# A change to a kernel

A Trainium2 kernel in raw Bass. Each change is traced through the code before it is run; then its result is given, and at the end why.

## The inputs

From the reference program:

~~~python
D_MODEL = 1024
BATCH = 1
SEQ = 512
DEPTH = 1
GRID_W = 64
PLE_DIM = 256
ATT_HEADS = 8
ATT_KV_HEADS = 2
HEAD_DIM = 128
Q_BLOCK = 128
ROPE_THETA = 10000.0
DN_HEADS = 8
DN_DK = 128
DN_DV = 128
CONV_K = 5
CHUNK = 64
EPS = 1e-6
ATT_W = ATT_HEADS * HEAD_DIM
KV_W = ATT_KV_HEADS * HEAD_DIM
DN_KW = DN_HEADS * DN_DK
DN_VW = DN_HEADS * DN_DV
IN_SIZES = (ATT_W, KV_W, KV_W, ATT_W,
            DN_KW, DN_KW, DN_VW, 2 * DN_HEADS, 2 * DN_HEADS, DN_VW,
            D_MODEL, D_MODEL)
IN_W = ATT_W + 2 * KV_W + ATT_W + 2 * DN_KW + DN_VW + 4 * DN_HEADS + DN_VW + 2 * D_MODEL
CTX_LEN = 256
GLA_HEADS = 4
GLA_DK = 64
GLA_DV = 128
GLA_WIDTH = GLA_HEADS * GLA_DV
GATE_RANK = 16
GATE_NORMALIZER = 16.0
POOL_WINDOWS = (2, 4, 8, 16)
POOL_GROUP = 128
POOL_WIDTH = POOL_GROUP * len(POOL_WINDOWS)
MIX_WIDTH = GLA_WIDTH + POOL_WIDTH
Q_COLS = GLA_HEADS * GLA_DK
K_COLS = GLA_HEADS * GLA_DK
V_COLS = GLA_WIDTH
G_COLS = GLA_WIDTH
A_COLS = 2 * GATE_RANK
OFF_K = Q_COLS
def setup_inputs(seed=0):
    out = dict(first_inputs(seed))
    for name, value in second_inputs(seed + 1).items():
        if name != "x":
            out[name + "_2"] = value
    return out
def setup_inputs(seed=0):
    import zlib
    import numpy as np
    out = dict(_drawn_inputs(seed))
    spreads = {}
    factors = {'q_norm': 7.639,
     'k_norm': 8.0,
     'ple_norm': 3.0,
     'norm1_g_2': 3.633,
     'b_decay_2': 3.991,
     'gla_norm_g_2': 23.201,
     'pool_scale_2': 15.747,
     'dn_norm': 5.037,
     'norm_post': 3.817,
     'norm2_g_2': 8.0}
    for name, (base, spread) in spreads.items():
        noise = np.random.default_rng([zlib.crc32(name.encode()), seed]).standard_normal(out[name].shape)
        drawn = base * np.exp(spread * noise) if base else spread * noise
        out[name] = __import__('jax').numpy.asarray(drawn.astype(out[name].dtype))
    for name, factor in factors.items():
        out[name] = (out[name] * factor).astype(out[name].dtype)
    return out
~~~

## The kernel

This version passes the check below. Parts that the changes do not touch are left out, as marked.

~~~python
import itertools
from contextlib import ExitStack
import numpy as np
import concourse.bass as bass
from concourse import mybir
F32 = mybir.dt.float32
U32 = mybir.dt.uint32
ALU = mybir.AluOpType
ACT = mybir.ActivationFunctionType
AXX = mybir.AxisListType.X
P = 128
SEQ, DM = 512, 1024
NT = SEQ // P
KC = DM // P
# ... lines 15 to 106 left out
def weight_order():
# ... lines 108 to 140 left out
    stream("plep", "w_ple_proj", 0, DM)
# ... lines 142 to 175 left out
        self.i, self.per, self.at = None, {}, None
# ... lines 177 to 207 left out
        self.at = (dict(self.raised), dict(self.followed))
# ... lines 209 to 211 left out
        for table, before in ((self.raised, self.at[0]), (self.followed, self.at[1])):
# ... lines 213 to 217 left out
def build(nc, a, out, dumps):
    ctx = ExitStack()
    with ctx:
# ... lines 221 to 245 left out
        ss = small[:, 0:64]
# ... lines 247 to 259 left out
        gtrow = sb("gtrow", DM)
        ARENA = 44100
        arena = sb("arena", ARENA)
        top = [0]
        def at(off, *shape):
            n = int(np.prod(shape))
            assert off + n <= ARENA, (off, n)
            top[0] = off + n
            v = arena[:, off:off + n]
            if len(shape) == 1:
                return v
            names = "abcde"[:len(shape)]
            return v.rearrange(f"p ({' '.join(names)}) -> p {' '.join(names)}",
                               **{k: s for k, s in zip(names[1:], shape[1:])})
        K = 256
        hT = at(0, KC, SEQ)
        mixT = at(16 * K, KC, SEQ)
        B = 32 * K
# ... lines 278 to 291 left out
        top[0] = B + 76 * K
# ... lines 293 to 296 left out
        jA = at(top[0], DM)
# ... lines 298 to 323 left out
        top[0] = D + 16 * K
# ... lines 325 to 358 left out
        mo = at(B + 16 * K, NT, DM)
        x1 = at(B + 32 * K, NT, DM)
        x1T = at(0, KC, SEQ)
        pinT = at(B + 48 * K, 2, SEQ)
        sg = at(B + 64 * K, NT, DM)
        et = at(B, NT, DM)
        hcT = at(16 * K, KC, CTX)
        ctxt = at(B + 56 * K, NTC, DM)
        rowv = at(B + 80 * K, DM)
        rowv2 = at(top[0], DM)
        tmpB = at(top[0], 2, SEQ)
        junk = at(top[0], DM)
        xn = at(B + 16 * K, NT, DM)
        h2T = at(0, KC, SEQ)
        q2T = at(B, 2, SEQ)
        k2T = at(B + 4 * K, 2, SEQ)
        g2T = at(B + 8 * K, H2, SEQ)
        catT = at(B + 16 * K, KC, SEQ)
        k2 = at(B + 48 * K, NT + NTC, 256)
        v2 = at(top[0], NT + NTC, 512)
        p2 = at(top[0], NT, 512)
        a2T = at(top[0], SEQ + CTX)
        wdec = at(top[0], 512)
        bdec = at(top[0], 512)
        wpool = at(top[0], len(WINDOWS), P)
        la_at = top[0] = top[0] + DM
        la = at(top[0], NT + NTC, 512)
        G = top[0]
        pm = at(G, 2, NT, SEQ)
        pmT = at(top[0], 2, SEQ)
        top[0] = G + 2048
        kst_at = top[0]
        kst = at(top[0], NT + NTC, 512)
        sq4 = at(top[0], H2, SEQ)
        top[0] -= H2 * SEQ
        eb = at(top[0], 2, SEQ)
        enb = at(top[0], 2, SEQ)
        dec2 = at(top[0], 2, 2, 12)
        swork = at(top[0], 2, 2, 2, P)
        qb = at(0, 2, 2, SEQ)
        kb = at(8 * K, 2, 2, SEQ)
        sprev = at(16 * K, 2, 2, 8, P)
        wo23 = [at(la_at, KC, WC), at(kst_at, KC, WC)]
        scm01, scm23 = at(G, 4, SEQ), at(B + 66 * K, 4, SEQ)
        scm = [scm01[:, n] for n in range(4)] + [scm23[:, n] for n in range(4)]
        term_c = [at(B + (16 + 4 * n) * K, 4, HALF_T) for n in range(4)]
        part_c = [at(147 * K, 4, WC), at(151 * K, 4, WC), at(115 * K, 4, WC)]
        held_c = [at(119 * K + n * SEQ, 2, HALF_T) for n in range(4)]
        wa2 = at(155 * K, KC, 32)
        q2tok = at(24 * K, NT, WC)
        zab = at(24 * K, 4, 512)
        rr = zab[:, 0]
        zabs = [zab[:, n] for n in range(4)] + [at(B + 16 * K, 2, 512)[:, n] for n in range(2)]
        x3 = x1
        x3n = at(B, NT, DM)
        h3T = h2T
        rowf = at(B + 16 * K, DM)
        rowg = at(B + 20 * K, DM)
        xg = at(B + 24 * K, 2, DM)
        lg = at(16 * K, NT, 4 + NE)
        rgrp = at(top[0], 3, NT, NG)
        rexp = at(top[0], NT, NE)
        rin = at(top[0], NT, EPG)
        rhot = at(top[0], 2, NT, EPG)
        rtmp = at(top[0], NT, EPG)
        rcol = at(top[0], 8, NT)
        rplace = at(top[0], NT, 2, NE)
        rthr = at(top[0], ROUNDS - 1)
        rpast = at(top[0], 2 * NT, ROUNDS - 1)
        rround = at(top[0], 2 * NT, ROUNDS)
        rfirst = at(top[0], NT, 2)
        rplaced = at(top[0], 2 * NT, CAP)
        rtok = at(top[0], NT, 2, NE)
        before_t = at(top[0], NT + 1, NE)
        assert top[0] <= 24 * K
        lshift = at(ARENA - NG - NE, NG + NE)
        xe = at(24 * K, 2, KC, P)
        yb = at(0, 2, DM)
        sil = at(8 * K, 2, DE)
        hid = at(10 * K, 2, DE)
        hidT = at(12 * K, 2, 2, P)
        win01 = at(B + 48 * K, 2, KC, 2 * DE)
        wout01 = at(top[0], 2, 2, DM)
        lexp = at(top[0], NT, NG + 1)
        pick = at(top[0], NT, 2, NE)
        picked = at(top[0], NT, NE)
        ewt = at(top[0], NT, 2)
        slot_f = at(top[0], NT, 2)
        tmax = at(top[0], 16)
        turns_u = at(top[0], 2).bitcast(U32)
        index = at(top[0], ROUNDS * NP + 4).bitcast(U32)
        y_index = at(top[0], ROUNDS * NP).bitcast(U32)
# ... lines 451 to 457 stand in the diff
        win = [win01[:, 0], win01[:, 1], wslot01[:, :, :].rearrange("p a (c n) -> p (a c) n", n=2 * DE),
               at(Y, KC, 2 * DE), at(B, KC, 2 * DE), at(B + 32 * K, KC, 2 * DE)]
        top[0] = Y + KC * 2 * DE
        wout = [wout01[:, 0], wout01[:, 1], at(top[0], 2, DM), at(top[0], 2, DM)]
        assert top[0] <= after_ygat
        top[0] = after_ygat
        row_f = at(top[0], ROUNDS * NP)
        row_k = at(top[0], ROUNDS * NP)
        tround = at(top[0], NT, 2)
        wout += [at(top[0], 2, DM), at(16 * K, 2, DM)]
        dummy = const[:, 0:DM]
        wout_early = {(0, 0): gtrow[:, :], (0, 1): const[:, C_HEAD:C_HEAD + DM]}
        def wout_home(n, x, c):
            if n == RING and (x, c) in wout_early:
                return wout_early[x, c]
            return wout[2 * (n % RING) + x][:, c, :]
        rkept = at(14 * K, NT, 2, CAP)
        mask_t = at(14 * K, NT, P)
        mask = arow.rearrange("p a n -> p (a n)").rearrange("p (t x n) -> p t x n", t=NT, x=2)
        last_wt = picked.rearrange("p t n -> p (t n)")[:, 0:4 * NT].rearrange("p (t k x) -> p t k x", t=NT, k=2)
        last_in = picked.rearrange("p t n -> p (t n)")[:, 4 * NT:6 * NT].rearrange("p (t k) -> p t k", k=2)
        READ = (1, 2, 0, 3)
        END = (1, 2, 0, 3)
        FOLDED = (0,)
        MASKED = (1, 2, 3, 0)
        def end_banks(t):
            return (psv, psv, pss, pss)[t][:, 2 * (t % 2):2 * (t % 2) + 2, :]
        def scratch(name, *shape):
            return nc.dram_tensor(name, list(shape), F32, kind="Internal").ap()
        xn_dram = scratch("xn_dram", SEQ + 1, DM)
        mix_dram = scratch("mix_dram", P * KC * SEQ)
        y_dram = scratch("y_dram", 2 * SEQ + 1, DM)
        x3_dram = scratch("x3_dram", SEQ, DM)
        gs_dram = scratch("gs_dram", 2, DM)
        psv = ctx.enter_context(nc.psum_tensor("psv", [P, 4, 512], F32))
        pss = ctx.enter_context(nc.psum_tensor("pss", [P, 4, 512], F32))
        names = """chain_v chain_s chain_p phase full_v free_v full_s free_s ld_const ld_vecs ld_rope
            ld_res ld_p ld_ctx ld_small ld_rowf ld_wrt silu_z xn_ready hT_ready
            rs_in rs_out atok_ready rope_ready qkT_ready negmax_ready probs_ready probsn_ready pT_ready
            oT_ready oz_ready ga_ready ga_step gg_ready gG_ready conv_ready silu_ready
            half_ready row_ready sq_ready on_ready dz_ready mixT_ready sums_ready
            x1_ready x1T_ready x2_ready mod_ready h2_ready hc_ready mT_ready
            k2_ready a2_ready absz_ready lz_ready la_ready bexp_ready qb_ready kexp_ready kst_ready
            sprev_ready sc_ready o2_ready sq2_ready rt2_ready cat_ready x3_raw x3_ready h3_ready lg_ready
            lexp_ready ld_out half_win win_used wout_used ld_gs yb_ready hidT_ready sil_ready hid_ready out_ready picked_ready icol_ready rows_saved first_ready
            table_ready index_ready xg_k0 xg_k1 xe_ready st_y0 st_y1
            turns_ready sil_used zeroed dbp_ready mask_turned mask_kept last_ready""".split()
        s = {n: sem(n) for n in names}
        for n in """mix_kept kk_ready bx_ready be_ready bn_ready bsub_ready rhs_ready ex_ready e_ready cc_ready z_ready
                tte_ready tt_ready vb_ready r_ready vn_ready kdec_ready st_ready o_ready at_pre at_ready sum_ready qs_ready tap_ready rk_in rk_out bt_ready
                part_ready term_ready mid_ready held_ready add_ready raw_ready corner_ready gate_ready term_q_ready""".split():
            s[n] = sem(n)
        for k in range(5):
            s["ld_w", k] = sem(f"ld_w{k}")
        for k in range(4):
            s["ld_tile", k] = sem(f"ld_tile{k}")
        for k in range(2):
            s["ld_pm", k] = sem(f"ld_pm{k}")
        for k in range(RING):
            s["ld_win", k] = sem(f"ld_win{k}")
            s["ld_wout", k] = sem(f"ld_wout{k}")
        weights = []
        blocks, slot_group = weight_order()
        n_wide = 0
        for key, name, col, n in blocks:
            if n == 32:
                weights.append((key, a["w_db"].rearrange("p (c n) -> p c n", n=n), KC, n))
                continue
            kc = KC * WC // n
            weights.append((key, a["w_blocks"][n_wide].rearrange("p (c n) -> p c n", n=n), kc, n))
            n_wide += 1
        wo23_src = [a["w_blocks"][n_wide + b].rearrange("p (c n) -> p c n", n=WC) for b in range(2)]
        slot_of, before, turn_of, last = [], [], [], {}
        for end, many in slot_group:
            start = len(slot_of)
            for n in range(start, end):
                own = sum(weights[i][0] == "plep" for i in range(start, n))
                k = 4 if weights[n][0] == "plep" else (n - start - own) % many
                slot_of.append(k)
                before.append(last.get(k, (-1, 0))[0])
# ... lines 538 to 639 left out
        S_NORM = 255
# ... lines 641 to 680 left out
        def _(pe):
# ... lines 682 to 771 left out
            def turn_chunks(v):
# ... lines 773 to 776 left out
                m.then_inc(s["full_s"], 1)
# ... lines 778 to 781 left out
            def ada_rows():
# ... lines 783 to 788 left out
                m.then_inc(s["full_s"], 1)
                used("s", ("ada", ada[0]), ("ada", ada[0] + 1))
                ada[0] += 2
            def ada_turn():
# ... lines 793 to 797 left out
                m.then_inc(s["full_s"], 1)
# ... lines 799 to 806 left out
            m.then_inc(s["full_s"], 1)
# ... lines 808 to 811 left out
            m.then_inc(s["full_s"], 1)
# ... lines 813 to 826 left out
            strips(bank("s"), w, hT, SEQ).then_inc(s["full_s"], 1)
# ... lines 828 to 849 left out
            for what, i in steps:
                h, t = divmod(i, NT)
                if what == "scores":
                    mm(bank("s"), qkT[:, h, t * P:(t + 1) * P], qkT[:, NH + h // (NH // NKV), :], start=True,
                       stop=True).then_inc(s["full_s"], 1)
# ... lines 855 to 861 left out
                elif what == "head":
                    L.need(s["pT_ready"], NT)
                    kv = 1280 + (i // (NH // NKV)) * HD
                    product(bank("s"), [(atok[:, k, kv:kv + HD], pT[:, i % 2, k, :]) for k in range(NT)])\
                        .then_inc(s["full_s"], 1)
# ... lines 867 to 892 left out
            def off_first(n):
# ... lines 894 to 902 left out
                m.then_inc(s["full_s"], 1)
            def off_second(n):
# ... lines 905 to 911 left out
                m.then_inc(s["full_s"], 1)
# ... lines 913 to 920 left out
            def new_values(n, hg):
# ... lines 922 to 931 left out
                m.then_inc(s["full_s"], 1)
# ... lines 933 to 951 left out
            for j in range(24 + 2):
# ... lines 953 to 971 left out
                if 0 <= i < 16:
# ... lines 973 to 977 left out
                    m.then_inc(s["full_s"], 1)
# ... lines 979 to 985 left out
                if j in KK_AT:
                    pe.wait_ge(s["silu_ready"], NH)
                    for q in KK_AT[j]:
# ... lines 989 to 993 left out
                        m.then_inc(s["full_s"], 1)
# ... lines 995 to 1095 left out
            for g in range(4 + 1):
# ... lines 1097 to 1102 left out
                if g >= 1:
                    L.need(s["mT_ready"])
                    o = bank("s")
                    mm(o, wpool[:, g - 1, :], pmT[:, (g - 1) % 2, :], start=True, stop=True)\
                        .then_inc(s["full_s"], 1)
# ... lines 1108 to 1110 left out
            for d in range(2):
                for m2 in range(2):
# ... lines 1113 to 1116 left out
                    m.then_inc(s["full_s"], 1)
# ... lines 1118 to 1120 left out
                    m.then_inc(s["full_s"], 1)
            for t in range(NT + NTC):
# ... lines 1123 to 1126 left out
                m.then_inc(s["full_s"], 1)
            def gate_row(c0):
# ... lines 1129 to 1132 left out
                m.then_inc(s["full_s"], 1)
            L.need(s["kst_ready"], NT + NTC)
            L.need(s["k2_ready"])
            for n in range(12):
                if n in (3, 5):
                    gate_row(0 if n == 3 else 4)
                if n == 9:
                    pe.wait_ge(s["ld_wrt"], 32)
                    o = bank("s")
                    product(o[:, 0:NG + NE], [(mod[:, 24 + c, 0:1].broadcast_to([P, P]), wrt[:, c, :])
                                              for c in range(KC)]).then_inc(s["full_s"], 1)
# ... lines 1144 to 1166 left out
            for m2 in range(2):
# ... lines 1168 to 1179 left out
                for hh in range(2):
                    m[hh].then_inc(s["full_s"], 1)
# ... lines 1182 to 1193 left out
            def turn_x3(t):
                L.need(s["x3_raw"])
                turn_features(x3[:, t, :])
# ... lines 1197 to 1200 left out
            m.then_inc(s["full_s"], 1)
            first = [bank("v") for _ in range(4)]
            for b in range(4):
                for c in range(4, KC):
                    mm(first[b][:, 0:WC], catT[:, c, 0:P], wo2[b][:, c, :], start=(c == 4), stop=False)
                if b == 1:
                    L.need(s["o2_ready"])
                    assert jobs["s"] == S_NORM, jobs["s"]
                    for h in range(H2):
                        hq = slice(h * 32, (h + 1) * 32)
                        mm(bank("s"), fold[hq, 0:1].broadcast_to([32, P]), rr[hq, :], start=True, stop=True)\
                            .then_inc(s["full_s"], 1)
# ... lines 1213 to 1251 left out
            for c0 in (0, 4):
# ... lines 1253 to 1256 left out
                m.then_inc(s["full_s"], 1)
# ... lines 1258 to 1265 left out
            m.then_inc(s["full_s"], 1)
# ... lines 1267 to 1270 left out
            def first_half(o, k, w, freed, second_half_ready, before):
# ... lines 1272 to 1281 left out
                m.then_inc(s["full_s"], 1)
            def turn_hid(o, k, before):
# ... lines 1284 to 1287 left out
                m.then_inc(s["full_s"], 1)
# ... lines 1289 to 1300 left out
            with pe.Fori(0, rounds) as r:
# ... lines 1302 to 1312 left out
                def turn_pair(n):
                    k = n % 2
                    pe.wait_ge(s[f"xg_k{k}"], r * (HALF * 16) + 16 * (n // 2 + 1))
# ... lines 1316 to 1368 left out
            for t in MASKED:
# ... lines 1370 to 1373 left out
                if t in FOLDED:
                    for n, rows_ in enumerate((x3[:, t, :], ygat[:, 0, t, :], ygat[:, 1, t, :])):
# ... lines 1376 to 1383 left out
        def _(sp):
            issued = [0]
            def load(dst, src, name):
                sp.dma_start(dst, src).then_inc(s[name], 16)
# ... lines 1388 to 1398 left out
            def load_win(n, x, part=0, parts=1):
                k = n % RING
                c = slice(part * KC // parts, (part + 1) * KC // parts)
                sp.dma_start(win[2 * k + x][:, c, :], win_src[n, x][:, c, :]).then_inc(s["ld_win", k], 16)
            def load_win_halves(n):
                k = n % RING
                for h, signal in ((0, s["half_win"]), (1, s["ld_win", k])):
                    c = slice(h * KC // 2, (h + 1) * KC // 2)
                    for x in range(2):
                        sp.dma_start(win[2 * k + x][:, c, :], win_src[n, x][:, c, :]).then_inc(signal, 16)
            def load_wout(n, x):
                k = n % RING
                sp.dma_start(wout[2 * k + x], wout_src[n, x]).then_inc(s["ld_wout", k], 16)
            def load_wout_early(x, c):
                sp.dma_start(wout_early[x, c], wout_src[RING, x][:, c, :]).then_inc(s["ld_pm", 0], 16)
            def save(t):
                sp.wait_ge(s["x3_ready"], t + 1)
                sp.dma_start(xn_dram[t * P:(t + 1) * P, :], x3n[:, t, :]).then_inc(s["ld_tile", t], 16)
                sp.dma_start(x3_dram[t * P:(t + 1) * P, :], x3[:, t, :]).then_inc(s["ld_tile", t], 16)
            def third_pair(t):
                sp.wait_ge(s["ld_tile", t], 48)
                sp.wait_ge(s["half_ready"], 2 * NT + NTC + t + 1)
                for x in range(2):
                    load_win(2, x, t, NT)
            for k in range(4):
                sp.dma_start(xr[:, 2 * k:2 * k + 2, :], a["x_t"][:, 2 * k:2 * k + 2, :]).then_inc(s["ld_tile", k], 16)
            stream_to(("qkv", 1))
            sp.wait_ge(s["ld_const"], 16)
            load(const[:, C_HEAD:], a["c_masks"][:, C_HEAD:], "ld_const")
            load(rope, a["c_rope"], "ld_rope")
            load(qkn[:, 0, :], a["q_norm"].partition_broadcast(P), "ld_rope")
            load(qkn[:, 1, :], a["k_norm"].partition_broadcast(P), "ld_rope")
            load(gpar[:, 0, :], a["a_log"].rearrange("a d h -> a (d h)").partition_broadcast(P), "ld_res")
            load(gpar[:, 1, :], a["dt_bias"].rearrange("a d h -> a (d h)").partition_broadcast(P), "ld_res")
            stream_to(("qkv", 3))
            sp.wait_ge(s["zeroed"], 2)
            load(y_dram[0:2 * SEQ, :].rearrange("(p r) (h n) -> p (r h) n", p=P, h=2),
                 arow.rearrange("p a n -> p (a n)").unsqueeze(1).broadcast_to([P, 16, 2 * WC]), "rows_saved")
            stream_to(("dz", 1))
            await_stage(sp, 3)
            stream_to(("gd", 1))
            for t in range(NTC):
                load(ctxt[:, t, :], a["ctx_2"][0, t * P:(t + 1) * P, :], "ld_ctx")
            load(mixT.rearrange("p c n -> p (c n)"), mix_dram.rearrange("(p n) -> p n", p=P), "mix_kept")
            load(rowv, a["norm_post"].partition_broadcast(P), "ld_res")
            load(rowv2, a["ple_norm"].partition_broadcast(P), "ld_res")
            stream_to(("gd", 3))
            load(pinT, a["p_t"], "ld_p")
            stream_to(("brd", 3))
            for t in range(NT):
                load(x1[:, t, :], a["x"][0, t * P:(t + 1) * P, :], "ld_res")
            load(wa2, a["w_a2"].rearrange("p (c n) -> p c n", n=32), "ld_p")
            stream_to(("vp2", 1))
            await_stage(sp, 4)
            load(bdec, a["b_decay_2"].rearrange("a d k -> a (d k)").partition_broadcast(P), "ld_small")
            sp.dma_start(gs_dram[0, :].rearrange("(c p) -> p c", p=P), gain[:, 16:24],
                         allow_slow_non_contiguous=True).then_inc(s["ld_gs"], 16)
            sp.dma_start(gs_dram[1, :].rearrange("(c p) -> p c", p=P), mod[:, 24:32, 0],
                         allow_slow_non_contiguous=True).then_inc(s["ld_gs"], 16)
            load(wpool, a["w_pool_2"][0].rearrange("g c d -> c g d"), "ld_small")
            for g in range(2):
                sp.dma_start(pm[:, g, :, :], a["c_pool"][:, g, :, :]).then_inc(s["ld_pm", g], 16)
            sp.wait_ge(s["zeroed"], 3)
            for q in range(4):
                for d in range(2):
                    load(wdec[32 * q + RANK * d:32 * q + RANK * (d + 1), d * 256:(d + 1) * 256],
                         a["w_decay_2"][0, d], "ld_small")
            stream_to(("qp2", 1))
            for g in range(2, 4):
                sp.wait_ge(s["full_v"], products_by["pool", g - 2])
                sp.dma_start(pm[:, g % 2, :, :], a["c_pool"][:, g, :, :]).then_inc(s["ld_pm", g % 2], 16)
            stream_to(("wo2", 1))
            sp.wait_ge(s["ld_gs"], 32)
            load(gsp[:, :, :], gs_dram.rearrange("a (p c) -> p a c", p=P), "ld_gs")
            load(wrt[:, :, 0:4], a["w_router_group_2"][0].rearrange("(c p) n -> p c n", p=P), "ld_wrt")
            load(wrt[:, :, 4:36], a["w_router_expert_2"][0].rearrange("(c p) n -> p c n", p=P), "ld_wrt")
            sp.wait_ge(s["kst_ready"], NT + NTC)
            load(wo23[0], wo23_src[0], "ld_small")
            sp.wait_ge(s["sprev_ready"], 1)
            load(wo23[1], wo23_src[1], "ld_small")
            sp.wait_ge(s["full_s"], products_by["attention", 0])
# ... lines 1480 to 1485 stand in the diff
            r, many = products_by["block", len(weights) - 1]
# ... lines 1487 to 1502 stand in the diff
            for x, c in wout_early:
                load_wout_early(x, c)
            load(rowf, a["final_norm_g_2"].rearrange("(a n) -> a n", a=1).partition_broadcast(P), "ld_rowf")
            sp.wait_ge(s["lexp_ready"], 4)
            sp.wait_ge(s["turns_ready"], 2)
            load_wout(2, 1)
            rounds = rounds_of(sp)
            with sp.Fori(0, rounds) as r:
                def next_win(n):
                    for part in range(pieces[n]):
                        sp.wait_ge(s["win_used"], r * FREED + (freed_by[n - RING] - pieces[n] + 1 + part))
                        if n == NP - 1:
                            load_win_halves(n)
                        else:
                            for x in range(2):
                                load_win(n, x, part, pieces[n])
                def next_wout(n, used):
                    sp.wait_ge(s["wout_used"], r * NP + used)
                    for x in range(2):
                        if n != RING or (x, 0) not in wout_early:
                            load_wout(n, x)
                next_win(RING)
                for n in range(RING + 1, NP - 2):
                    next_win(n)
                    next_wout(n - 1, n - RING)
                next_wout(NP - 3, NP - 2 - RING)
                next_win(NP - 2)
                next_wout(NP - 2, NP - 1 - RING)
                next_win(NP - 1)
                next_wout(NP - 1, NP - RING)
                with sp.If(r + 1 < rounds):
                    for x, c in wout_early:
                        load_wout_early(x, c)
                    for k in range(RING):
                        used = max(n for n in range(NP) if n % RING == k) + 1
                        sp.wait_ge(s["win_used"], r * FREED + freed_by[used - 1])
                        for part in range(pieces[k]):
                            for x in range(2):
                                load_win(k, x, part, pieces[k])
                        sp.wait_ge(s["wout_used"], r * NP + used)
                        for x in range(2):
                            sp.dma_start(wout[2 * k + x], wout_src[k, x]).then_inc(s["ld_wout", k], 16)
            sp.wait_ge(s["win_used"], last_of(sp) * 4 + 3)
            def x3_again(t):
                sp.dma_start(x3[:, t, :], x3_dram[t * P:(t + 1) * P, :]).then_inc(s["ld_tile", t], 16)
            for t in READ[:2]:
                x3_again(t)
            for k in range(2):
                sp.wait_ge(s[f"st_y{k}"], rounds * (NP // 2 * 16) + 16 * (1 - k))
            for t in READ:
                if t in READ[2:]:
                    x3_again(t)
                for k in range(2):
                    sp.dma_start(ygat[:, k, t, :], y_dram[k * SEQ + t * P:k * SEQ + (t + 1) * P, :])\
                        .then_inc(s["ld_tile", t], 16)
            for n, t in enumerate(END):
                sp.wait_ge(s["out_ready"], n + 1)
                sp.dma_start(out[0, t * P:(t + 1) * P, :], x3[:, t, :]).then_inc(s["ld_out"], 16)
            for name, ap in dumps:
                sp.dma_start(name, ap).then_inc(s["ld_out"], 16)
            sp.wait_ge(s["ld_out"], 16 * (NT + len(dumps)))
        @block.scalar
        def _(act):
            L = Lane(act, s["chain_s"])
            seen = [0]
            A = nc.scalar.activation
            def full():
                L.need(s["full_s"])
                seen[0] += 1
                return pss[:, (seen[0] - 1) % 4, :]
            def evict(dst, n, sig, func=ACT.Copy, **kw):
                b = full()
                src = b[:, 0:n]
                if len(dst.shape) == 3:
                    src = src.rearrange("p (a b) -> p a b", b=dst.shape[2])
                L.did(A(dst, src, func, **kw), s[sig] if sig else None, [s["free_s"]])
            def root(v):
                L.need(s["rs_in"])
                L.did(A(v, v, ACT.Sqrt), s["rs_out"])
            ada = [0, 0]
            def ada_rows():
                b = full()
                if not ada[0]:
                    act.wait_ge(s["rows_saved"], 16)
# ... lines 1587 to 1617 left out
            L.did(A(ss[:, 0:NT], b[:, 0:NT], ACT.Sqrt, bias=eps, scale=1.0 / DM), s["rs_out"], [s["free_s"]])
# ... lines 1619 to 1862 left out
            L.did(A(ss[:, 32:32 + NT], ss[:, 32:32 + NT], ACT.Sqrt, bias=eps, scale=1.0 / DM), s["rs_out"])
# ... lines 1864 to 1919 left out
            L.need(s["full_s"], H2)
# ... lines 1921 to 1928 left out
            L.need(s["lg_ready"])
# ... lines 1930 to 1935 left out
            def silu_of(k, job):
                L.need(s["full_s"])
                L.need(s["sil_used"])
                L.did(A(sil[:, k, :], pss[:, (q0 + job) % 4, 0:DE], ACT.Silu), None, [s["sil_ready"]])
            def hid_turned(k, job):
                L.need(s["full_s"])
# ... lines 1942 to 1944 left out
            followed = {s["full_s"]: 2 * NP, s["sil_used"]: NP, s["mask_turned"]: 1}
# ... lines 1946 to 1962 left out
            def root_of(n):
# ... lines 1964 to 1967 left out
                else:
                    act.wait_ge(s["x3_ready"], NT + n + 1 - sum(u in FOLDED for u in END[:n]))
                    x = x3[:, t, :]
                L.did(A(ygat[:, 0, t, :], x, ACT.Square, accum_out=ss[:, t:t + 1]), s["sq_ready"])
                L.did(A(ss[:, t:t + 1], ss[:, t:t + 1], ACT.Sqrt, bias=eps, scale=1.0 / DM), s["rs_out"])
            root_of(0)
            for t in FOLDED:
                act.wait_ge(s["ld_tile", t], 96)
                for k in range(2):
                    ins = A(ygat[:, k, t, :], ygat[:, k, t, :], ACT.Copy, scale=ewt[:, t, k:k + 1])
# ... lines 1978 to 1981 left out
        def _(pool):
# ... lines 1983 to 2060 left out
            pool.wait_ge(s["full_s"], score_job[6 * NT - 1] + 1)
# ... lines 2062 to 2147 left out
            def gather(k, rows_):
                nc.gpsimd.indirect_dma_start(
                    xg[:, k, :], None, xn_dram, bass.IndirectOffsetOnAxis(rows_, 0),
                    bounds_check=SEQ, oob_is_err=False).then_inc(s[f"xg_k{k}"], 16)
# ... lines 2152 to 2164 left out
            pool.wait_ge(s["rows_saved"], 16 * 2)
# ... lines 2166 to 2204 left out
            for k in range(2):
                pool.wait_ge(s[f"xg_k{k}"], last * 16 + 32)
                pool.wait_ge(s[f"st_y{k}"], last * 16 + (32 - 16 * k))
        @block.vector
        def _(dve):
# ... lines 2210 to 2219 left out
            def squares(v, dst, j):
                L.did(V.tensor_tensor_reduce(j, v, v, 1.0, 0.0, ALU.mult, ALU.add, dst))
# ... lines 2222 to 2328 left out
            for i in range(NH * NT + 1):
                if i < NH * NT:
                    dve.wait_ge(s["full_s"], score_job[i] + 1)
# ... lines 2332 to 2568 left out
            for t in range(NTC):
                squares(ctxt[:, t, :], ctx_ss[:, t:t + 1], junk)
            L.did(V.tensor_scalar(ctx_ss, ctx_ss, 1.0 / DM, EPS, ALU.mult, ALU.add), s["rs_in"])
# ... lines 2572 to 2601 left out
            def add_normed(x, v, row):
                inv_root(ss[:, 0:NT], DM)
# ... lines 2604 to 2613 left out
            for t in (2, 3):
                squares(mo[:, t, :], ss[:, t:t + 1], junk)
            L.need(s["corner_ready"])
            raw21(14, held_w, corner_t(mo, 14, 1, 0))
            squares(mo[:, 1, :], ss[:, 1:2], tmpB.rearrange("p a n -> p (a n)"))
# ... lines 2619 to 2645 left out
            for t in (0, 1):
                gated_embedding(t, 1)
                squares(et[:, t, :], ss[:, t:t + 1], junk)
# ... lines 2649 to 2655 left out
            for t in range(NT):
                turned(h2T, t, gain[:, 0:8], mod[:, 0:8, 0], "h2_ready")
            dve.wait_ge(s["half_ready"], 2 * NT + NTC)
            term(term_c[0], quarter(h2T, 0, 1), quarter(h2T, 0, 0))
            term(term_c[1], quarter(h2T, 1, 1), term_c[0])
            term(term_c[2], quarter(h2T, 1, 1), quarter(h2T, 0, 1))
            term(term_c[3], quarter(h2T, 1, 0), term_c[1])
            add_second(17, held_c)
            recombine(17, held_c, None, corner_c)
            for c0, n in ((0, SEQ), (SEQ, CTX)):
                b = full()
                L.did(V.tensor_copy(a2T[:, c0:c0 + n], b[:, 0:n]), s["a2_ready"], [s["free_v"]])
            add_second(18, held_c)
            recombine(18, held_c, None, corner_c)
            add_second(19, held_c)
            recombine(19, held_c, g2T)
            add_second(20, held_c)
            recombine(20, held_c, None, corner_c)
            dve.wait_ge(s["ld_small"], 16 * 10)
            for t in range(NT + NTC):
                z = la[:, t, :]
                b = full()
                add(z, b, bdec, s["free_v"])
                L.did(V.scalar_tensor_tensor(zabs[t], z, -1.0, z, ALU.mult, ALU.max), s["absz_ready"])
            for g in range(4):
                b = full()
                if g >= 2:
                    dve.wait_ge(s["cat_ready"], g - 1)
                L.did(V.tensor_copy(pmT[:, g % 2, :], b), s["mT_ready"], [s["free_v"]])
                if g == 1:
                    for t in range(NT + NTC):
                        L.need(s["lz_ready"])
                        z = la[:, t, :]
                        L.did(V.scalar_tensor_tensor(z, z, 0.0, zabs[t], ALU.min, ALU.subtract), s["la_ready"])
            phase(5)
            for n in range(4):
                d, m2 = divmod(n, 2)
                L.need(s["bexp_ready"], 2)
                mul(qb[:, d, m2, :], q2T[:, m2, :], eb[:, n % 2, :])
                mul(kb[:, d, m2, :], k2T[:, m2, :], enb[:, n % 2, :], s["qb_ready"])
            for t in range(NT + NTC):
                L.need(s["kexp_ready"])
                kv = kst[:, t, :].rearrange("p (d n) -> p d n", d=2)
                mul(kv, kv, k2[:, t, :].unsqueeze(1).broadcast_to([P, 2, 256]), s["kst_ready"])
            L.did(V.memset(swork[:, 0, :, :, :], 0.0))
            for n in range(12):
                for d in range(2):
                    b = full()
                    c = chunk_col(d, n)
                    if n == 11:
                        L.raise_(s["free_v"])
                        continue
                    ins = [V.scalar_tensor_tensor(state_at(d, m2, n + 1), state_at(d, m2, n), dec2[:, d, m2, c:c + 1],
                                                  b[:, m2 * P:(m2 + 1) * P], ALU.mult, ALU.add) for m2 in range(2)]
                    L.go(ins[0])
                    if d:
                        L.did(ins[1], s["free_v"])
                    else:
                        L.go(ins[1], s["free_v"])
                if n % 2 == 0 and n < 2 * H2:
                    m2, d = divmod(n // 2, 2)
                    for hh in range(2):
                        b = full()
                        mul(by4(scm[2 * (2 * m2 + hh) + d]), by4(b), over(blk[d], 4), s["sc_ready"], [s["free_v"]])
            L.raise_(s["sprev_ready"])
            for h in range(H2):
                L.need(s["rt2_ready"])
                o = catT[:, h, :]
                L.did(V.scalar_tensor_tensor(o, o, cols[:, V_GLA:V_GLA + 1], g2T[:, h, :], ALU.mult, ALU.mult))
            L.need(s["rt2_ready"])
            L.did(V.reciprocal(rr, rr), s["o2_ready"])
            for h in range(H2):
                dve.wait_ge(s["full_s"], S_NORM + H2)
                mul(catT[:, h, :], catT[:, h, :], pss[:, (S_NORM + h) % 4, :], s["cat_ready"], [s["free_s"]])
            L.did(V.memset(zero, 0.0))
            tmp = scm01[:, 0, 0:WC]
            def turned_x3(t):
                turned(h3T, t, gain[:, 16:24], None, "h3_ready")
            def logits(t):
                b = full()
                L.did(V.scalar_tensor_tensor(lg[:, t, :], b[:, 0:NG + NE], ss[:, t:t + 1], lshift, ALU.mult, ALU.add),
                      s["free_v"])
            def norm(t):
                squares(x3[:, t, :], ss[:, t:t + 1], scm01[:, 2:4, :].rearrange("p a n -> p (a n)"))
                inv_root(ss[:, t:t + 1], DM)
            for t in range(NT):
                for b2 in range(4):
                    if t and b2 == 2:
                        turned_x3(t - 1)
                    cs = slice(b2 * WC, (b2 + 1) * WC)
                    b = full()
                    mul(tmp, b[:, 0:WC], gtrow[:, cs], s["free_v"])
                    add(x1[:, t, cs], x1[:, t, cs], tmp, s["x3_raw"] if b2 == 3 else None)
                if t == NT - 1:
                    dve.sem_inc(s["phase"])
                if t:
                    logits(t - 1)
                if t < NT - 1:
                    norm(t)
                    scale(x3n[:, t, :], x3[:, t, :], ss[:, t:t + 1], s["x3_ready"])
            turned_x3(NT - 1)
            norm(NT - 1)
            scale(x3n[:, NT - 1, :], x3[:, NT - 1, :], ss[:, NT - 1:NT], s["x3_ready"])
            iota = const[:, C_IOTA:C_IOTA + NE]
            rev = const[:, C_REV:C_REV + EPG]
            L.did(V.tensor_copy(ycol, spare.broadcast_to([P, 2])), s["index_ready"])
            scale(rthr, iota[:, 1:ROUNDS], float(CAP))
            logits(NT - 1)
            def along(v, m):
                return v.unsqueeze(2).broadcast_to([P, v.shape[1], m])
            def first_largest(hot, at_, v, most, tmp):
                n = v.shape[2]
                L.did(V.tensor_reduce(most, v, AXX, ALU.max))
                L.did(V.tensor_tensor(tmp, v, along(most, n), ALU.is_ge))
                mul(tmp, tmp, over(rev[:, 0:n], NT))
                L.did(V.tensor_reduce(at_, tmp, AXX, ALU.max))
                L.did(V.tensor_tensor(hot, tmp, along(at_, n), ALU.is_ge))
            gmax, gat, e1, e2, at1, at2, den, _ = [rcol[:, k, :] for k in range(8)]
            ghot = rgrp[:, 1]
            first_largest(ghot, gat, lg[:, :, 0:NG], gmax, rgrp[:, 0])
            ghot_e = ghot.unsqueeze(3).broadcast_to([P, NT, NG, EPG])
            by_group = rexp.rearrange("p t (g e) -> p t g e", g=NG)
            mul(by_group, lg[:, :, 4:36].rearrange("p t (g e) -> p t g e", g=NG), ghot_e)
            L.did(V.tensor_reduce(rin, rexp.rearrange("p t (g e) -> p t e g", g=NG), AXX, ALU.add))
            first_largest(rhot[:, 0], at1, rin, e1, rtmp)
            L.did(V.scalar_tensor_tensor(rin, rhot[:, 0], -1e30, rin, ALU.mult, ALU.add))
            first_largest(rhot[:, 1], at2, rin, e2, rtmp)
            L.did(V.tensor_tensor(lexp[:, :, 0:NG], lg[:, :, 0:NG], along(gmax, NG), ALU.subtract))
            L.did(V.tensor_tensor(lexp[:, :, NG], e2, e1, ALU.subtract), s["lg_ready"])
            for k in range(2):
                o = pick[:, :, k, :].rearrange("p t (g e) -> p t g e", g=NG)
                mul(o, ghot_e, rhot[:, k].unsqueeze(2).broadcast_to([P, NT, NG, EPG]))
            add(picked, pick[:, :, 0, :], pick[:, :, 1, :])
            L.did(V.memset(before_t[:, 0, :], 0.0))
            for t in range(NT):
                add(before_t[:, t + 1, :], before_t[:, t, :], picked[:, t, :],
                    s["picked_ready"] if t == NT - 1 else None)
            mul(rtok, pick, const[:, C_TOK:C_TOK + 2 * NT].rearrange("p (t k) -> p t k", k=2).unsqueeze(3)
                .broadcast_to([P, NT, 2, NE]))
            L.need(s["lexp_ready"])
            e = lexp[:, :, NG]
            L.did(V.tensor_reduce(den, lexp[:, :, 0:NG], AXX, ALU.add))
            L.did(V.scalar_tensor_tensor(den, e, 1.0, den, ALU.add, ALU.mult))
            L.did(V.reciprocal(ewt[:, :, 0], den))
            mul(ewt[:, :, 1], ewt[:, :, 0], e)
            b = full()
            place = b[:, 0:NT * NE].rearrange("p (t n) -> p t n", t=NT).unsqueeze(2).broadcast_to([P, NT, 2, NE])
            mul(rplace, pick, place)
            rnd, slf = tround.rearrange("p t k -> p (t k)"), slot_f.rearrange("p t k -> p (t k)")
            L.did(V.tensor_reduce(slot_f, rplace, AXX, ALU.add))
            places = over(const[:, C_IOTA:C_IOTA + CAP], 2 * NT)
            L.did(V.tensor_tensor(rplaced, along(slf, CAP), places, ALU.is_equal), s["first_ready"])
            L.did(V.tensor_reduce(tmax[:, 2:3], b[:, NT * NE:(NT + 1) * NE], AXX, ALU.max), s["free_v"])
            L.did(V.tensor_tensor(rpast, along(slf, ROUNDS - 1), over(rthr, 2 * NT), ALU.is_ge))
            L.did(V.tensor_reduce(rnd, rpast, AXX, ALU.add))
            fst = rfirst.rearrange("p t k -> p (t k)")
            L.did(V.scalar_tensor_tensor(fst, rnd, float(-CAP), slf, ALU.mult, ALU.add))
            L.did(V.tensor_tensor(rround, along(rnd, ROUNDS), over(iota[:, 0:ROUNDS], 2 * NT), ALU.is_equal))
            first_round = slice(0, NP)
            b = full()
            L.did(V.tensor_scalar(row_f[:, first_round], b[:, first_round], float(NOWHERE), spare, ALU.add, ALU.min),
                  s["free_v"])
            L.did(V.tensor_scalar(row_k[:, first_round], row_f[:, first_round], float(SEQ), float(-SEQ), ALU.is_ge,
                                  ALU.mult))
            add(row_k[:, first_round], row_k[:, first_round], row_f[:, first_round])
            L.did(V.tensor_copy(index[:, first_round], row_k[:, first_round]), s["index_ready"])
            L.did(V.tensor_copy(y_index[:, first_round], row_f[:, first_round]))
# ... lines 2823 to 2884 left out
            def weighted(n):
                t = END[n]
                dve.wait_ge(s["ld_tile", t], 96)
                for k in range(2):
                    L.did(V.scalar_tensor_tensor(x3[:, t, :], ygat[:, k, t, :], ewt[:, t, k:k + 1], x3[:, t, :],
                                                 ALU.mult, ALU.add))
            def add_last(n):
                t = END[n]
                dve.wait_ge(s["last_ready"], MASKED.index(t) + 1)
                add(x3[:, t, :], x3[:, t, :], end_banks(t).rearrange("p c n -> p (c n)"), s["x3_ready"])
            def scaled(n):
                t = END[n]
                x = end_banks(t).rearrange("p c n -> p (c n)") if t in FOLDED else x3[:, t, :]
# ... lines 2898 to 2900 left out
                L.did(V.scalar_tensor_tensor(x3[:, t, :], x, r, rowf, ALU.mult, ALU.mult), s["out_ready"])
# ... lines 2902 to 2910 left out
_OUT = (1, SEQ, DM)
# ... lines 2912 to 2924 left out
~~~

## The check

Each version is built for the chip and then run in the instruction-level simulator with its race detector on. The run must end, and the outputs must be finite and agree with the reference within bounds. A version can fail by a data race, a semaphore race, a deadlock, NaN or inf, wrong values, a read of memory that it has not written, or a refusal by the build. The simulator fills memory that was never written with NaN and refuses most reads of bytes that still belong to an earlier tile.

## Change 1, to the kernel above

~~~diff
--- before.py
+++ after.py
@@ -451,7 +451,7 @@
         icol = at(top[0], 2).bitcast(U32)
         ycol = at(top[0], 2).bitcast(U32)
         zero = arow[:, 0, 0:P]
-        ygat = at(top[0], 2, NT, DM)
+        ygat = at(131 * K, 2, NT, DM)
         Y = top[0] - 2 * NT * DM
         after_ygat = top[0]
         tok_at = at(0, NT, 2, ROUNDS, NE)
@@ -1480,6 +1480,9 @@
             for x in range(2):
                 load_win(0, x)
             load_wout(2, 0)
+            sp.wait_ge(s["full_s"], S_NORM)
+            for x in range(2):
+                load_wout(1, x)
             for t in range(NT - 1):
                 save(t)
                 third_pair(t)
@@ -1487,16 +1490,11 @@
             sp.wait_ge(s["full_" + r], many)
             load_win(1, 0)
             await_stage(sp, 6)
+            load_win(1, 1)
             for x in range(2):
                 load_wout(0, x)
+            load(xn_dram[SEQ:, :].rearrange("o (p n) -> (o p) n", p=KC), zero[0:KC, :], "rows_saved")
             save(NT - 1)
-            load(xn_dram[SEQ:, :].rearrange("o (p n) -> (o p) n", p=KC), zero[0:KC, :], "rows_saved")
-            load_win(1, 1)
-            for x in range(2):
-                load_wout(1, x)
-            sp.wait_ge(s["lg_ready"], 1)
-            for k in range(2):
-                sp.wait_ge(s[f"xg_k{k}"], 16)
             third_pair(NT - 1)
             for k in range(2):
                 sp.wait_ge(s[f"st_y{k}"], 16)
~~~

### Trace

1. The diff, hunk by hunk.
 - `ygat` moves from `top[0]` to `131 * K`. `Y`, `after_ygat`, `win[3]`, `wout[2]`, `wout[3]`, `row_f`, `row_k`, `tround` and `wout[4]` follow it.
 - SP gains a wait `full_s >= S_NORM`, then `load_wout(1, x)` into `wout[2]` and `wout[3]`.
 - `load_win(1, 1)` into `win[3]` moves to just after `await_stage(sp, 6)`. The `xn_dram[SEQ:]` row load moves before `save(NT - 1)`. The waits on `lg_ready` and `xg_k0/1` go.

2. Sizes, in fp32 elements per partition. `wout` halves are `(2, DM)`, and `sil = at(8 * K, 2, DE)` followed by `hid` at `10 * K` fits DE = 256. `win[3]` is then 8 × 512 = 4096. 131·256 = 33536, and `ygat` is 8192, so Y = 33536 and `after_ygat` = 41728.
 - `win[3]`: 33536..37632
 - `wout[2]`: 37632..39680
 - `wout[3]`: 39680..41728

 The assert `top[0] <= after_ygat` holds with equality.

3. Does the tail still fit? With ROUNDS·NP = 128 (ROUNDS 8, NP 16, inferred from the sizes, as the constants are left out), `row_f` and `row_k` take 256, `tround` 8 and `wout[4]` 2048, ending at 44040. `lshift` starts at 44100 − 36 = 44064. The small tiles before `ygat` run from 32768: 20+256+128+8+8+16+2+132+128+2+2 = 702, ending at 33470, below 33536. Space is sufficient by 66 elements there and by 24 elements, 96 bytes, before `lshift`.

4. Which older tiles lie there? `k2` starts at 20480, and with NTC = 2 the chain is 22016, 25088, 27136, 27904, 28416, 28928, 29440. Adding DM gives `la_at` = 30464. `la` ends at 33536, so G = 33536.
 - `scm01`: 33536..35584
 - `kst_at`: 35584, with `kst` to 38656 and `wo23[1]` to 37632
 - `eb`: to 39680; `enb`: to 40704; `dec2`: to 40752; `swork`: to 41776
 - `sq4`: 38656..40704

5. Is `load_wout(1, x)` too early for `kst`, `sq4` and `swork`? `wo23[1]` ends exactly where `wout[2]` starts. SP has already waited `sprev_ready`, raised after the DVE state loop. On PE a `full_s` increment stands just before the `first` banks, and `jobs["s"] == S_NORM` is asserted before the next s job, so `full_s` = 255 means all earlier s products are complete. The Trainium skill's TensorE page says matmuls complete in program order. The reads of `sq4` are in left-out lines before that increment, by the printed structure. No printed later use of those older tiles touches 37632..41728, so this place closes.

6. Is `load_win(1, 1)` too early? It writes all of 33536..37632. The two DMA conditions before it are `full_r` for the last weight block and stage 6. `full_r` covers PE's reads of `wo23[1]`. On DVE, in the loop over t:
 - t = 0, 1, 2: four column products through `tmp = scm01[:, 0, 0:WC]`, then `norm(t)`, whose junk output is `scm01[:, 2:4, :]`.
 - t = 3: four products, then `if t == NT - 1: dve.sem_inc(s["phase"])`, then `logits(2)`. After the loop come `turned_x3(3)` and `norm(NT - 1)`.

 So DVE raises `phase` before the last `norm`. That `norm` runs `squares(x3[:, 3, :], ss[:, 3:4], scm01[:, 2:4, :]...)`, which writes 1024 junk elements at 34560..35584.

7. Can anything order that write against the DMA? The old order had `save(NT - 1)` first, with `sp.wait_ge(s["x3_ready"], 4)`, and the fourth `x3_ready` comes from the `scale` after `norm(3)`. Now that wait follows `load_win(1, 1)`. The body of `await_stage` is left out, but DVE's only printed increment after `phase(5)` is the one above, and it precedes the write. DVE needs `h3` turns from PE before `norm(3)`, and nothing there waits for `ld_win`. Both sides write 34560..35584 unordered; junk landing second would also corrupt the expert weights.

8. The remaining moves. `zero` is memset before the phase increment, so the row load reads written bytes. `third_pair(3)` keeps its `ld_tile` and `half_ready` waits. Removing the `xg` waits only frees SP earlier; pool's own order of gathers is left out.

9. Forecast: the space sums and the early `wout` loads hold. The fault is the unordered write pair on `win[3]` and the squares scratch in `scm01[:, 2:4]`, present on every schedule because no semaphore joins them. The race detector should report it before any value comparison.

Verdict before the run: it fails with a data race (chance of passing: 5 in 100).

### Result

The version failed with a data race.

~~~text
RaceCondition: Single-core race (core 0)
WRITE(arena) without proper synchronization with prior op WRITE(arena) that updates ld_win1 to 32, but this WRITE only waited on ld_win1 >= 0. The prior op is SDMA packets on HWDGE queue of SP (qSPDynamicHW) engines 0,1,2,3,4,5,6,7,8,9,10,11,12,13,14,15 (#147 on engine 0).
Prior Instruction I-6589 :  SP DMACopy wait:S[full_s]>=262 out=[dt.float32@arena_set+33536:[[44100, 128], [1, 4096]]] in=[dt.float32@w_expert_in_2_set+1572864:[[4096, 128], [1, 4096]]] queue=qSPDynamicHW mode=Copy oob_is_err=True cce_op=AluOpType.bypass single_packet=False ant_dge_precooked=True  update:S[ld_win1]+=16
Current Instruction I-12742 : DVE TENSOR_TENSOR_REDUCE out=[dt.float32@arena_set+34560:[[44100, 128], [1, 1024]], dt.float32@small_set+3:[[256, 128], [1, 1]]] in=[dt.float32@arena_set+19456:[[44100, 128], [1, 1024]], dt.float32@arena_set+19456:[[44100, 128], [1, 1024]], 0, 1] isa_opcode=174 verify=True op_name=TENSOR_TENSOR_REDUCE rd1_en=True subdim=0 shape=CustomDveShape.TTSS imm2=0.0 row=1 perf_max=0 stateful=False 
~~~

## Trying a fix

Steps 6 and 7 found it: I-6589 is `load_win(1, 1)` at 33536, 4096 long; I-12742 is the last `squares`, at 34560. A repair must order that load behind `norm(NT - 1)`; the fourth `x3_ready`, already awaited in `save(NT - 1)`, does so.

~~~diff
--- before.py
+++ after.py
@@ -1491,9 +1491,9 @@
             load_win(1, 0)
             await_stage(sp, 6)
-            load_win(1, 1)
             for x in range(2):
                 load_wout(0, x)
             load(xn_dram[SEQ:, :].rearrange("o (p n) -> (o p) n", p=KC), zero[0:KC, :], "rows_saved")
             save(NT - 1)
+            load_win(1, 1)
             third_pair(NT - 1)
             for k in range(2):
~~~

The fourth `x3_ready` follows the last `norm`, so the moved load comes after the scratch write; no count or address changes. The early `wout` loads, the earlier row load and the dropped `lg_ready` and `xg_k` waits stay. Those could hide a second fault: `third_pair(NT - 1)` may now run ahead of the gathers, but its own `ld_tile` and `half_ready` waits cover tile 3. The left-out lines of pool and scalar remain the risk, so passing is likely but not certain. Chance of passing: 83 in 100.

The patched version passed the check.

The run confirms that the race is gone and that no second fault shows; the patched version was not run on a chip. The patch cures the fault but gives up the hoist of `load_win(1, 1)` over `save(NT - 1)`. "A repair must order that load" is too strong: junk space outside `win[3]` for the last `norm` would also serve. The trust in `half_ready` leans on left-out lines, and the dropped waits were not tested alone.

## Why change 1 failed

The rule comes from the code and the message: two writers of the same bytes that nothing else orders need a wait, or a chain of waits, between them. In the kernel before the change, `load_win(1, 1)` followed `save(NT - 1)`, whose wait for `x3_ready` 4 is met only by the `scale` after the last norm.

A run on a chip could give wrong values (none was made). The Trainium skill's overview says engines run in parallel unless a semaphore orders them and calls unsynchronised access to the same memory a real hazard. Squares landing after the DMA would corrupt expert weights.

The trace in hindsight. One clause of step 6 is not borne out by the printed code: `full_r` is the wait for the last entry of `weights`, and `wo23[1]` is not in that list but is loaded apart from `wo23_src`, so that wait is not shown to cover PE's reads of `wo23[1]`. DVE's phase increment, which follows its `full()` for all sixteen column products, does come after those reads. The forecast does not rest on that clause. Step 6 also counts only two conditions before the load, but SP has passed earlier waits too, `x3_ready >= 3` in `save(2)` among them; that one covers the norms of tiles 0 to 2 and not the last. Step 4 leaves out `pm`, `pmT`, two of the `part_c` tiles and `wa2`, which lie in the same space; the patched run showed no fault from them. Steps 6 and 7 decided it, and the message also confirms Y = 33536.

Step 3 took ROUNDS·NP = 128 from inference. Step 5 rested on left-out lines for the reads of `sq4`, and steps 6 and 7 on the unprinted body of `await_stage`; the message settles that it did not protect the pair.

The patched version keeps the early `load_wout(1, x)`, the new space layout and the dropped `lg_ready` and `xg_k` waits. It passed, so in the simulator the layout of step 3 fits and the doubts of steps 5 and 8 brought no fault. The trace named no second fault.

To carry over. When a DMA load is moved ahead of a wait, check whether that wait was what ordered the load after an engine's accesses to the same bytes, junk output included, and whether the waits that remain can be met before those accesses are done.
